# A change to a kernel

A Trainium2 kernel in raw Bass. Each change is traced through the code before it is run; then its result is given, and at the end why.

## The inputs

From the reference program:

~~~python
D_MODEL = 1024
BATCH = 1
SEQ = 512
DEPTH = 1
DEC_BATCH = 8
DEC_SEQ = 1
PAST_LEN = 4096
PAGE_SIZE = 128
HG_HEADS = 8
HG_FDIM = 64
HG_IDIM = 64
HG_W = HG_HEADS * HG_FDIM
HG_IW = HG_HEADS * HG_IDIM
RET_HEADS = 4
RET_DK = 128
RET_DV = 128
RET_QW = RET_HEADS * RET_DK
RET_VW = RET_HEADS * RET_DV
D_FF = 2816
CONV_W = 3
PLE_DIM = 256
CHUNK = 64
ROPE_BASE = 10000.0
EPS = 1e-6
IN_SPLITS = (HG_W, HG_W, HG_IW, HG_IW, RET_QW, RET_QW, RET_VW, RET_VW, D_MODEL, D_MODEL)
IN_COLS = 2 * HG_W + 2 * HG_IW + 2 * RET_QW + 2 * RET_VW + 2 * D_MODEL
kernel_name = 'hybrid_hgrn2_retention_convffn_step'
_drawn_inputs = setup_inputs
def setup_inputs(seed: int = 0) -> dict:
    key = jax.random.key(seed)
    ks = jax.random.split(key, 24)
    def nrm(k, shape, scale):
        return jax.random.normal(k, shape, jnp.float32) * scale
    def gain(k, shape):
        return 1.0 + 0.05 * jax.random.normal(k, shape, jnp.float32)
    return {
        'x_prompt': nrm(ks[0], (BATCH, SEQ, D_MODEL), 1.0),
        'x_sample': nrm(ks[1], (DEC_BATCH, DEC_SEQ, D_MODEL), 1.0),
        'state_hgrn': nrm(ks[2], (DEPTH, DEC_BATCH, HG_HEADS, HG_FDIM, HG_IDIM), 0.5),
        'state_ret': nrm(ks[3], (DEPTH, DEC_BATCH, RET_HEADS, RET_DK, RET_DV), 1.0),
        'state_conv': nrm(ks[4], (DEPTH, DEC_BATCH, CONV_W - 1, D_FF), 1.0),
        'p_prompt': nrm(ks[5], (DEPTH, BATCH, SEQ, PLE_DIM), 1.0),
        'p_sample': nrm(ks[6], (DEPTH, DEC_BATCH, DEC_SEQ, PLE_DIM), 1.0),
        'lb_logits': nrm(ks[7], (DEPTH + 1, HG_W), 0.5),
        'w_in': nrm(ks[8], (DEPTH, D_MODEL, IN_COLS), D_MODEL ** -0.5),
        'g_mix': gain(ks[9], (DEPTH, D_MODEL)),
        'g_hg_out': gain(ks[10], (DEPTH, HG_IW)),
        'g_ret_out': gain(ks[11], (DEPTH, RET_VW)),
        'w_br_hg': nrm(ks[12], (DEPTH, HG_IW, D_MODEL), HG_IW ** -0.5),
        'w_br_ret': nrm(ks[13], (DEPTH, RET_VW, D_MODEL), RET_VW ** -0.5),
        'w_out': nrm(ks[14], (DEPTH, D_MODEL, D_MODEL), D_MODEL ** -0.5),
        'g_ffn': gain(ks[15], (DEPTH, D_MODEL)),
        'w_up': nrm(ks[16], (DEPTH, D_MODEL, 2 * D_FF), D_MODEL ** -0.5),
        'conv_w': nrm(ks[17], (DEPTH, CONV_W, D_FF), CONV_W ** -0.5),
        'conv_b': nrm(ks[18], (DEPTH, D_FF), 0.01),
        'w_down': nrm(ks[19], (DEPTH, D_FF, D_MODEL), D_FF ** -0.5),
        'g_ple': gain(ks[20], (DEPTH, D_MODEL)),
        'w_ple': nrm(ks[21], (DEPTH, PLE_DIM, D_MODEL), PLE_DIM ** -0.5),
        'w_ple_gate': nrm(ks[22], (DEPTH, D_MODEL, D_MODEL), D_MODEL ** -0.5),
        'g_final': gain(ks[23], (D_MODEL,)),
    }
def setup_inputs(seed=0):
    import zlib
    import numpy as np
    out = dict(_drawn_inputs(seed))
    spreads = {}
    factors = {'g_hg_out': 3.11, 'g_ret_out': 3.579, 'conv_b': 8.0, 'g_ple': 26.488}
    for name, (base, spread) in spreads.items():
        noise = np.random.default_rng([zlib.crc32(name.encode()), seed]).standard_normal(out[name].shape)
        drawn = base * np.exp(spread * noise) if base else spread * noise
        out[name] = __import__('jax').numpy.asarray(drawn.astype(out[name].dtype))
    for name, factor in factors.items():
        out[name] = (out[name] * factor).astype(out[name].dtype)
    return out
~~~

## The kernel

This version passes the check below. Parts that the changes do not touch are left out, as marked.

~~~python
import concourse.bass as bass
from concourse import mybir
from contextlib import ExitStack
NT = 512
NS = 8
TT = NT + NS
HT = TT // 2
DM = 1024
DC = DM // 128
CH = 128
NCH = NT // CH
LV = 7
# ... lines 13 to 16 left out
WMAX = FC // 2 * 128
# ... lines 18 to 25 left out
    def __init__(self, eng, sem, after=None):
        self.eng, self.sem, self.base, self.k, self.it, self.per = eng, sem, 0, 0, 0, 0
        self.after = after
    def loop(self, it, per):
        self.base, self.k, self.it, self.per = self.base + self.k, 0, it, per
    def end(self, rounds):
        assert self.k == self.per, (self.k, self.per)
        self.base, self.k, self.it, self.per = self.base + rounds * self.per, 0, 0, 0
# ... lines 34 to 39 left out
def hybrid_layer(nc, x_prompt, x_sample, state_hgrn, state_ret, state_conv, p_prompt, p_sample,
# ... lines 41 to 44 left out
    fp, fr, u32 = mybir.dt.float32, mybir.dt.float32r, mybir.dt.uint32
    ALU, ACT = mybir.AluOpType, mybir.ActivationFunctionType
    MUL, ADD, SUB = ALU.mult, ALU.add, ALU.subtract
# ... lines 48 to 50 left out
    win_v, wbh_v, wbr_v, wout_v = tiles(w_in), tiles(w_br_hg), tiles(w_br_ret), tiles(w_out)
    wup_v, wdn_v, wpl_v, wpg_v = tiles(w_up), tiles(w_down), tiles(w_ple), tiles(w_ple_gate)
    COL = {n: i for n, i in zip(("hq", "hf", "hi", "hg", "rq", "rk", "rv", "rg"), range(0, 32, 4))}
    COL.update(ga=32, gb=40)
# ... lines 55 to 57 left out
    def at(name, shape, off, dt=fp):
        size = 4
        for n in shape[1:]:
            size *= n
        assert off + size <= 212832, (name, off + size)
        return nc.alloc_sbuf_tensor_at(name, shape, dt, offset=base + off)
# ... lines 64 to 75 left out
    raw = [r(f"raw{i}", [128, WMAX]) for i in range(2)]
    whi = [r(f"whi{i}", [128, WMAX], fr) for i in range(2)]
    wlo = [r(f"wlo{i}", [128, WMAX], fr) for i in range(2)]
# ... lines 79 to 84 left out
    ones128 = r("ones128", [128, 128])
    ones1024 = r("ones1024", [128, 128])
    vc = r("vc", [128, 136])
    lbt = r("lbt", [128, 6, 4])
    eps = r("eps", [128, 1])
    ssx = r("ssx", [128, 8])
    ot = r("ot", [128, 512])
    ident = cst[:, offs["ident"]:offs["ident"] + 128]
# ... lines 93 to 102 left out
    xah = r("xah", [128, DC, TT], fr)
    xal = r("xal", [128, DC, TT], fr)
# ... lines 105 to 120 left out
    AR0 = r.at
# ... lines 122 to 144 left out
    r = Region(T0, r.at)
# ... lines 146 to 150 left out
    ktk = at("ktk", [128, 512], r.at)
    sgf = r("sgf", [128, TT])
    rst = r("rst", [128, 4, 128])
    ss = at("ss", [128, 8, 64], r.at)
    zq = [at(f"zq{i}", [128, 4, 2, CH // 2], o)
          for i, o in enumerate((T0 + 10400, r.at + 2048, r.at - 2048, T0 + 3 * TT * 4))]
    rsm = r("rsm", [128, 8, 128])
# ... lines 158 to 168 stand in the diff
    ahl = at("ahl", [128, 4, TT], G0, fr)
    arh = at("arh", [128, 4, TT], G0 + 8 * TT * 4, fr)
    arl = at("arl", [128, 4, TT], AG0, fr)
    A0, B0, H0 = 49152, 49152 + 91520, 49152 + 91520 + 33280
    r = Region(A0, B0)
# ... lines 174 to 176 left out
    xbh = r("xbh", [128, DC, TT], fr)
    xbl = r("xbl", [128, DC, TT], fr)
    r = Region(H0, 212832)
    hT = r("hT", [128, DC, TT])
# ... lines 181 to 202 left out
    yT = r("yT", [128, DC, TT])
    ytok = r("ytok", [128, 5, DM])
    rt = r("rt", [128, 5])
    ctx = ExitStack()
    with ctx:
        def sem(name):
            return ctx.enter_context(nc.semaphore(name))
        acc = [ctx.enter_context(nc.psum_tensor(f"acc{i}", [128, 2, 512], fp)) for i in range(2)]
        lvb = ctx.enter_context(nc.psum_tensor("lvb", [128, 2, 512], fp))
        ob = ctx.enter_context(nc.psum_tensor("ob", [128, 512], fp))
        mb = ctx.enter_context(nc.psum_tensor("mb", [128, 512], fp))
# ... lines 214 to 219 stand in the diff
        lv_full = sem("lv_full")
        zq_ready = sem("zq_ready")
        sc_full = sem("sc_full")
        merged = sem("merged")
        lv_free = [sem(f"lv_free{i}") for i in range(2)]
        misc_full = sem("misc_full")
        misc_free = sem("misc_free")
        ident_loaded = sem("ident_loaded")
        const_loaded = sem("const_loaded")
        vec_loaded = sem("vec_loaded")
        x_loaded = [sem(f"x_loaded{i}") for i in range(5)]
        set_up = sem("set_up")
# ... lines 232 to 241 stand in the diff
        lb_exp = sem("lb_exp")
        xt_stored = sem("xt_stored")
        sig_ready = sem("sig_ready")
        f_done = sem("f_done")
        swapped = sem("swapped")
# ... lines 247 to 305 left out
        def unit(sec, k, it):
            return it * 4 + (SEC[sec][0] + k)
        def parts(sec, k, it, per=4):
            return it * per + (SEC[sec][1] + k)
        def tidx(sec, k, it, per=4):
            return it * (per // 2) + (SEC[sec][2] + k) // 2
        def two(ap):
            return ap.rearrange("p (a b) -> p a b", a=2)
        def ps2(t, lo=0, hi=128):
            return acc[t % 2][lo:hi, :, 0:HT]
        def m4(ap):
# ... lines 317 to 324 stand in the diff
            xp = x_prompt[0].rearrange("(i p) n -> p i n", p=128)
            sp.dma_start(xtok[0:NS, 4, :], x_sample[:, 0, :]).then_inc(x_loaded[4], 16)
            for i in range(NCH):
                sp.dma_start(xtok[:, i, :], xp[:, i, :]).then_inc(x_loaded[i], 16)
            for src, b, row in ((g_mix[0], 0, 8), (lb_logits, 0, 0), (g_ffn[0], 0, 16), (g_ple[0], 0, 24),
                                (g_final, 0, 32), (g_hg_out[0], 0, 40), (g_ret_out[0], 0, 44),
                                (conv_w[0], 1, 0), (conv_b[0], 1, 66)):
                rows = src.rearrange("(c p) -> c p", p=128) if len(src.shape) == 1 \
                    else src.rearrange("i (c p) -> (i c) p", p=128)
                sp.dma_start(vrow[row:row + rows.shape[0], b, :], rows).then_inc(vec_loaded, 16)
            def load(sec, k, it, srcs):
                u = unit(sec, k, it)
                sp.wait_ge(lo_ready, u + 1)
                if len(srcs) == 1:
                    n = (srcs[0].shape[1] + 1) // 2
                    srcs = [srcs[0][:, 0:n], srcs[0][:, n:]]
                at0 = 0
                for src in srcs:
                    n = src.shape[1]
                    dst = raw[k % 2][:, at0 * 128:(at0 + n) * 128].rearrange("p (c n) -> p c n", n=128)
                    sp.dma_start(dst, src).then_inc(raw_loaded[k % 2], 16)
                    at0 += n
            for sec, names in (("A", ("hq", "hf")), ("V", ("hi", "hg"))):
# ... lines 348 to 355 stand in the diff
                for k, n in enumerate(("rq", "rk", "rv", "rg")):
                    load("B", k, it, [win_v[:, :, it + COL[n], :]])
            with sp.Fori(0, 4) as it:
                for k in range(4):
                    load("C", k, it, [win_v[:, :, it * 2 + (COL["ga" if k % 2 == 0 else "gb"] + k // 2), :]])
            with sp.Fori(0, 2) as it:
                for k in range(4):
                    load("D", k, it, [wbh_v[:, :, it * 4 + k, :], wbr_v[:, :, it * 4 + k, :]])
            sp.wait_ge(h_loaded, 16)
            sp.dma_start(ptok[:, 0:NCH, :], p_prompt[0, 0].rearrange("(i p) n -> p i n", p=128)).then_inc(p_loaded, 16)
            sp.dma_start(ptok[0:NS, 4, :], p_sample[0, :, 0, :]).then_inc(p_loaded, 16)
            sp.dma_start(conv_sample[0, :, 0, :], state_conv[0, :, 1, :]).then_inc(stored, 16)
            with sp.Fori(0, 2) as it:
# ... lines 369 to 376 left out
            for it in range(2):
                for k in range(4):
                    load("H", k, it, [wpg_v[:, :, it * 4 + k, :], wpl_v[:, :, it * 4 + k, :]])
                if it == 0:
                    for b in range(2):
                        sp.wait_ge(lv_free[b], L_H // 2)
                    sp.dma_start(conv_prompt[0, 0], csr[0:2, :]).then_inc(stored, 16)
                    sp.dma_start(conv_sample[0, :, 1, :], csr[2:10, :]).then_inc(stored, 16)
            yp = y_prompt[0].rearrange("(i p) n -> p i n", p=128)
            for i in range(5):
                for b in range(2):
                    sp.wait_ge(y_scaled[b], i + 1)
                if i < NCH:
                    sp.dma_start(yp[:, i, :], ytok[:, i, :]).then_inc(stored, 16)
                else:
                    sp.dma_start(y_sample[:, 0, :], ytok[0:NS, 4, :]).then_inc(stored, 16)
            sp.wait_ge(xt_stored, 16)
            sp.wait_ge(ss_stored, 80)
            sp.wait_ge(rsm_stored, 80)
            sp.wait_ge(stored, 16 * 11)
        @block.tensor
        def _(pe):
            def taken():
                pe.sem_inc(pe_passed, 1)
            def level(n):
                return lvb[:, n % 2, :]
            def wait_level(base, k, it, per):
                pe.wait_ge(lv_free[k % 2], it * (per // 2) + (base + k) // 2)
            def wait_misc(base, k, it, per):
                pe.wait_ge(misc_free, it * per + (base + k))
            def product(sec, k, it, slot, tile, chunks, w0, xh, xl, first=True, last=True, tper=4,
                        wait_unit=True, chunk_wait=None, into=None):
                if wait_unit:
                    pe.wait_ge(hi_ready, unit(sec, k, it) + 1)
                    pe.wait_ge(lo_ready, unit(sec, k, it) + 3)
                if first and into is None:
                    pe.wait_ge(acc_free[tile % 2], tidx(sec, tile, it, tper))
                sums = acc[tile % 2] if into is None else into
                n = len(chunks)
                for i, c in enumerate(chunks):
                    if chunk_wait:
                        chunk_wait(c)
                    w = slice((w0 + i) * 128, (w0 + i + 1) * 128)
                    for q, (wt, xx) in enumerate(((whi, xh), (whi, xl), (wlo, xh))):
                        for b in range(2):
                            mm = pe.matmul(sums[:, b, 0:HT], wt[slot][:, w],
                                           xx[:, c, b * HT:(b + 1) * HT],
                                           start=first and i == 0 and q == 0,
                                           stop=last and i == n - 1 and q == 2)
# ... lines 426 to 490 stand in the diff
                    mm = pe.transpose(lvb[:, 0, i * 128:(i + 1) * 128], hiT[:, i * 128:(i + 1) * 128], ident)
                mm.then_inc(v_full, 1)
                pe.transpose(lvb[0:NS, 1, 0:128], hiT[:, NT:TT], ident).then_inc(v_full, 1)
            for it in range(2):
                for k in range(4):
                    if it == 0 and k == 0:
                        def columns_split(c):
                            if c == 4:
                                pe.wait_ge(lo_ready, 3)
# ... lines 500 to 516 stand in the diff
                    if k % 2:
                        pe.wait_ge(acc_free[0], tidx("V", k - 1, it) + 1)
                        pe.wait_ge(v_taken, it * 4 + k)
                        v_transposes()
            def scores(use, it):
                levels = [l for l in (2 * use, 2 * use + 1) if l < LV]
# ... lines 523 to 525 left out
                if use == 3:
                    for c in range(4):
                        for r in range(2):
                            rows = slice(64 * r, 64 * r + 64)
# ... lines 530 to 541 left out
            def halves(k, it, between):
                product("B", k, it, k % 2, k, range(4), 0, xah, xal, last=False)
                between()
                product("B", k, it, k % 2, k, range(4, 8), 4, xah, xal, first=False, wait_unit=False)
            with pe.Fori(0, 4) as it:
# ... lines 547 to 557 left out
                mm.then_inc(misc_full, 1)
# ... lines 559 to 573 left out
                mm.then_inc(misc_full, 1)
                def head_squares():
                    pe.wait_ge(sq_ready, it + 1)
                    wait_misc(M_B, 2, it, 4)
                    pe.matmul(mb[:], blk64, sq[:], start=True, stop=True).then_inc(misc_full, 1)
# ... lines 579 to 589 left out
                mm.then_inc(misc_full, 1)
# ... lines 591 to 651 left out
            with pe.Fori(0, 2) as it:
                for k in range(4):
                    product("E", k, it, k % 2, k, C8, 0, xah, xal,
                            chunk_wait=(lambda c: pe.wait_ge(mix_lo, c + 2)) if k == 0 else None)
# ... lines 656 to 675 left out
            def half_sum(k, it):
                if k < 2:
                    pe.wait_ge(ac_lo, FC // (2 - k) + 1)
                product("G", k, it, k % 2, k // 2, range(11 * (k % 2), 11 * (k % 2) + 11), 0, ach, acl,
                        first=k % 2 == 0, last=k % 2 == 1, tper=2)
# ... lines 681 to 694 left out
            def wait_bank(n):
                pe.wait_ge(lv_free[n % 2], L_Y // 2 + n // 2)
            def y_tile(j, n):
# ... lines 698 to 703 left out
                mm.then_inc(lv_full, 1)
            for j in range(DC):
# ... lines 706 to 711 left out
                if j == 1:
                    for b in range(2):
                        pe.wait_ge(lv_free[b], L_Y // 2)
                product("H", k, it, k % 2, 2 * k, C8, 0, xbh, xbl, tper=8,
                        chunk_wait=wait_tile if j == 0 else None, into=lvb if j == 1 else None)
                product("H", k, it, k % 2, 2 * k + 1, range(2), 8, pxh, pxl, tper=8, wait_unit=False)
# ... lines 718 to 734 left out
            token_sums(tg, True).then_inc(misc_full, 1)
            y_tile(7, 7)
        @block.scalar
        def _(act):
            step = Steps(act, act_s)
            act.sem_inc(ss_stored, 16)
            act.sem_inc(rsm_stored, 16)
            def taken():
                act.sem_inc(act_passed, 1)
            def hi(sec, k, it, size=None):
                act.wait_ge(raw_loaded[k % 2], it * 64 + 32 * ((SEC[sec][0] + k) // 2 + 1))
                n = size or SIZE[sec]
                act.activation(whi[k % 2][:, 0:n], raw[k % 2][:, 0:n], ACT.Copy).then_inc(hi_ready, 1)
            def done(sec, k, it, per=4):
                act.wait_ge(part_done, parts(sec, k, it, per) + 1)
            def ahead(sec, k, it, nxt=None):
                if k < 2:
                    hi(sec, k + 2, it)
                elif nxt is None:
                    hi(sec, k - 2, it + 1)
                else:
                    hi(nxt, k - 2, 0)
            act.dma_start(cst[:, 0:offs["cos"]], consts[:, 0:offs["cos"]]).then_inc(ident_loaded, 16)
            act.wait_ge(set_up, 4)
            act.activation(ssx[:, 5:6], eps[:], ACT.Sqrt)
# ... lines 760 to 779 stand in the diff
            act.sem_inc(v_taken, 1)
            for it in range(2):
                for k in range(4):
                    done("A", k, it)
                    ahead("A", k, it, "V" if it else None)
# ... lines 785 to 791 left out
            def branch_hi(t, it, n):
                act.wait_ge(a_done, it + (n + 1))
                taken()
                act.activation(chunk(t, it), m4(ot[:]), ACT.Copy).then_inc(ah_hi, 1)
            def pad_queries(l, it):
# ... lines 797 to 801 left out
                for p in range(2):
                    rows = slice(64 * p, 64 * p + 64)
                    src = lq[l % 4][rows].rearrange("k c (b two h) -> k c b two h", two=2, h=hb)[:, :, :, 1, :]
                    dst = zq[l % 4][rows, :, p, :].rearrange("k c (b h) -> k c b h", h=hb)
                    ins = act.activation(dst, src, ACT.Copy)
                ins.then_inc(zq_ready, 1)
            for it in range(2):
                for k in range(4):
                    done("V", k, it)
                    ahead("V", k, it)
                    if k % 2 == 0:
                        act.wait_ge(v_full, it * 4 + (k + 1))
                        act.activation(two(hiT[:]), ps2(0), ACT.Copy).then_inc(acc_free[0], 1)
                    else:
# ... lines 816 to 818 left out
                        cols = slice(it * 256 + 128 * (k // 2), it * 256 + 128 * (k // 2) + 128)
                        act.activation(vhg[:, :, cols], m4(lvb[:, 0, :]), ACT.Copy).then_inc(v_taken, 1)
                        act.wait_ge(v_full, it * 4 + (k + 2))
                        taken()
                        act.activation(v8h[:, cols], lvb[0:NS, 1, 0:128], ACT.Copy).then_inc(v_taken, 1)
# ... lines 824 to 827 left out
            act.activation(ones128r[:], ones128[:], ACT.Copy).then_inc(sums_ready, 1)
            act.wait_ge(v_taken, 9)
            act.dma_start(vs_dram[0], v8h[:]).then_inc(vs_stored, 16)
            def hgrn_chunk(it, last=False):
                act.wait_ge(misc_full, it * 4 + (M_B - 2))
                taken()
                act.activation(vst[:], vhg[:, it, :], ACT.Copy).then_inc(vst_ready, 1)
                act.wait_ge(ss_stored, it * 16 + 16)
                act.wait_ge(misc_full, it * 4 + M_B)
# ... lines 837 to 840 left out
                for k, scale in ((0, 1.0), (1, KSCALE)):
# ... lines 842 to 847 left out
                    if k == 0:
                        act.wait_ge(vs_stored, 16)
                        for h2 in range(2):
                            v = vs_dram[0, :, bass.ds(it * 128 + 64 * h2, 64)]
                            act.dma_start(vb[64 * h2:64 * h2 + 64, 0:512].rearrange("k (b v) -> k b v", b=NS),
                                          v.unsqueeze(0).broadcast_to([64, NS, 64])).then_inc(vb_loaded, 16)
# ... lines 854 to 969 left out
            def ffn(it, nxt=None, first=False):
                for k in range(4):
# ... lines 972 to 977 left out
                    if k % 2 == 0:
# ... lines 979 to 981 left out
                        act.activation(cv[:, 0:NT], ab[k // 2][:, 0:NT], ACT.Identity,
                                       scale=vc[:, bass.ds(it * 2 + (48 + k // 2), 1)],
                                       bias=vc[:, bass.ds(it * 2 + (48 + 3 * FC + k // 2), 1)]).then_inc(c_first, 1)
# ... lines 985 to 989 left out
                    else:
                        act.wait_ge(act_ready, it * 2 + (k // 2 + 2))
                        taken()
                        act.activation(ach[:, it * 2 + k // 2, :], gg[:], ACT.Copy).then_inc(ac_hi, 1)
# ... lines 994 to 997 left out
            def down(it, nxt=None):
                for k in range(4):
# ... lines 1000 to 1003 left out
                    if nxt and k < 3:
                        w = min(512, FF - 2 * k * 512)
                        act.wait_ge(lv_full, L_S + 2 * k + 1)
                        act.activation(csr[:, 2 * k * 512:2 * k * 512 + w], lvb[0:10, 0, 0:w],
                                       ACT.Copy).then_inc(lv_free[0], 1)
# ... lines 1009 to 1013 left out
            def y_copy(j, n):
                act.wait_ge(lv_full, L_Y + n + 1)
                act.activation(ytok[:, 0:NCH, j * 128:(j + 1) * 128], m4(lvb[:, 0, :]), ACT.Copy)\
                    .then_inc(lv_free[0], 1)
            for j in range(DC):
# ... lines 1019 to 1031 left out
                act.activation(yT[:, j, :], hT[:, j, :], ACT.Copy, scale=vc[:, 32 + j:33 + j]).then_inc(y_ready, 1)
# ... lines 1033 to 1036 left out
            act.wait_ge(misc_full, M_G + 1)
            act.activation(rt[:, 0:4], mb[:, 0:4], ACT.Sqrt, bias=eps[:])
            act.activation(rt[0:NS, 4:5], mb[0:NS, 4:5], ACT.Sqrt, bias=eps[0:NS]).then_inc(misc_free, 1)
            act.wait_ge(rt_ready, 1)
            act.wait_ge(lv_free[1], L_Y // 2 + 3)
            act.wait_ge(ys_taken, 1)
            for i in range(5):
                n = 128 if i < 4 else NS
                act.activation(ytok[0:n, i, 0:YSPLIT], ytok[0:n, i, 0:YSPLIT], ACT.Copy,
                               scale=rt[0:n, i:i + 1]).then_inc(y_scaled[0], 1)
        @block.vector
        def _(dve):
            def taken():
# ... lines 1050 to 1055 stand in the diff
                dve.wait_ge(hi_ready, unit(sec, k, it) + 1)
                n = SIZE[sec]
                dve.tensor_tensor(wlo[k % 2][:, 0:n], raw[k % 2][:, 0:n], whi[k % 2][:, 0:n].bitcast(fp),
                                  SUB).then_inc(lo_ready, 1)
            def done(sec, k, it, per=4):
                dve.wait_ge(part_done, parts(sec, k, it, per) + 1)
            def ahead(sec, k, it, nxt=None):
                if k < 2:
                    lo(sec, k + 2, it)
                elif nxt is None:
                    lo(sec, k - 2, it + 1)
# ... lines 1067 to 1120 stand in the diff
            step(dve.tensor_tensor(lbt[:, 3, :], lbt[:, 1, :], lbt[:, 5, :], MUL))
            step(dve.tensor_scalar(lbt[:, 4, :], lbt[:, 3, :], -1.0, 1.0, MUL, ADD))
# ... lines 1123 to 1128 stand in the diff
                    j = it * 2 + k // 2
                    if k % 2 == 0:
                        dve.wait_ge(sig_ready, it * 2 + (k // 2 + 1))
                        dve.tensor_tensor(two(qT[:, j, :]), ps2(0), two(sg[k // 2][:]), MUL).then_inc(acc_free[0], 1)
                    else:
                        dve.wait_ge(acc_free[1], tidx("A", k, it) + 1)
                        dve.tensor_scalar(fT[:, j, :], sgf[:], lbt[:, 4, bass.ds(it * 2 + k // 2, 1)],
                                          lbt[:, 3, bass.ds(it * 2 + k // 2, 1)], MUL, ADD).then_inc(f_done, 1)
            with dve.Fori(0, 2) as it:
                for k in range(4):
                    done("V", k, it)
                    ahead("V", k, it)
# ... lines 1141 to 1148 left out
            def merge(use, it):
                for n in (2 * use, 2 * use + 1):
# ... lines 1151 to 1153 left out
                    if n == LV:
                        dve.copy_predicated(
                            sfull[:], ident.bitcast(u32).unsqueeze(1).broadcast_to([128, 8, CH]),
                            lvb[:, 1, 0:8].unsqueeze(2).broadcast_to([128, 8, CH])).then_inc(merged, 1)
                        continue
                    hb = 1 << n
                    dst = sfull[:].rearrange("s e (b two h) -> s e b two h", two=2, h=hb)
                    on = msk[:, n * 64:(n + 1) * 64].rearrange("s (b h) -> s b h", h=hb).unsqueeze(1)\
                        .broadcast_to([128, 8, 64 // hb, hb])
                    src = lvb[:, n % 2, :].rearrange("s (e b h) -> s e b h", e=8, h=hb)
                    dve.copy_predicated(dst[:, :, :, 1, :], on, src).then_inc(merged, 1)
            def rotate(dst, k, it):
                step(dve.tensor_tensor(xs[k][:], xs[k][:], sinT, MUL))
                dve.wait_ge(acc_free[k], tidx("B", k, it) + 1)
                dve.tensor_tensor(dst, dst, xs[k][:], ADD).then_inc(rot_done, 1)
            def chunk(t, c):
                return t[:, :, bass.ds(c * CH, CH)]
            def gate_outputs(gate, it, n, per=1):
                step(dve.reciprocal(rs[:], rs[:]))
                dve.wait_ge(ah_lo, it * per + (n + 1))
                dve.tensor_tensor(ot[:], ob[:], rs[:], MUL).then_inc(o_free, 1)
                dve.wait_ge(o_free, it + (n + 2))
                dve.tensor_tensor(m4(ot[:]), m4(ot[:]), chunk(gate, it), MUL).then_inc(a_done, 1)
            def branch_lo(t_lo, t_hi, it, n):
                dve.wait_ge(ah_hi, it + (n + 1))
                dve.tensor_tensor(chunk(t_lo, it), m4(ot[:]), chunk(t_hi, it).bitcast(fp), SUB).then_inc(ah_lo, 1)
# ... lines 1180 to 1235 left out
            with dve.Fori(0, 4) as it:
# ... lines 1237 to 1264 left out
                cols = qT[:, it, NT:TT], qr[:, it, NT:TT]
# ... lines 1266 to 1338 left out
            def ffn(it, nxt=None, first=False):
                for k in range(4):
# ... lines 1341 to 1361 left out
                    else:
# ... lines 1363 to 1366 left out
                        dve.tensor_tensor(acl[:, j, :], gg[:], ach[:, j, :].bitcast(fp), SUB).then_inc(ac_lo, 1)
# ... lines 1368 to 1373 left out
            def down(it, nxt=None):
                for k in range(4):
# ... lines 1376 to 1381 left out
                    if nxt and k < 3:
                        n = 2 * k + 1
                        w = min(512, FF - n * 512)
                        dve.wait_ge(lv_full, L_S + n + 1)
                        dve.tensor_copy(csr[:, n * 512:n * 512 + w], lvb[0:10, 1, 0:w]).then_inc(lv_free[1], 1)
# ... lines 1387 to 1390 left out
            def y_copy(j, n):
                dve.wait_ge(lv_full, L_Y + n + 1)
                dve.tensor_copy(ytok[:, 0:NCH, j * 128:(j + 1) * 128], m4(lvb[:, 1, :])).then_inc(lv_free[1], 1)
            for j in range(DC):
# ... lines 1395 to 1410 left out
                if j == 4:
                    dve.tensor_copy(ytok[0:NS, 4, 0:512], ob[0:NS, :]).then_inc(ys_taken, 1)
            dve.wait_ge(h_new, DC + 1)
            dve.tensor_tensor(tg[:], hT[:, DC - 1, :], hT[:, DC - 1, :], MUL).then_inc(sq_last, 1)
            dve.wait_ge(misc_free, M_G + 1)
            dve.reciprocal(rt[:, 0:4], rt[:, 0:4])
            dve.reciprocal(rt[0:NS, 4:5], rt[0:NS, 4:5]).then_inc(rt_ready, 1)
            dve.wait_ge(rt_ready, 1)
            dve.wait_ge(lv_free[0], L_Y // 2 + 4)
            dve.wait_ge(lv_full, L_Y + 8)
            for i in range(5):
                n = 128 if i < 4 else NS
                if i < 4:
                    last, from_sbuf = lvb[:, 1, i * 128:(i + 1) * 128], 896
                else:
                    last, from_sbuf = ob[0:NS, :], 512
                dve.tensor_scalar(ytok[0:n, i, YSPLIT:from_sbuf], ytok[0:n, i, YSPLIT:from_sbuf], rt[0:n, i:i + 1],
                                  None, MUL)
                dve.tensor_scalar(ytok[0:n, i, from_sbuf:], last, rt[0:n, i:i + 1], None, MUL).then_inc(y_scaled[1], 1)
        @block.gpsimd
        def _(pool):
            def taken():
                pool.sem_inc(pool_passed, 1)
            step = Steps(pool, pool_s, taken)
            for first in (act_ready, ssq_ready):
# ... lines 1436 to 1441 stand in the diff
            def first_level(c):
                step(pool.tensor_tensor(lk[0][:], one[:].unsqueeze(2).broadcast_to([128, 4, CH]), chunk(fT, c), SUB))
                pool.tensor_tensor(lq[0][:], chunk(qT, c), chunk(fT, c), MUL)
                pool.tensor_tensor(qk[:], chunk(qT, c), lk[0][:], MUL).then_inc(prep, 1)
            def next_level(l, c=None):
# ... lines 1447 to 1464 left out
            def outer(k, w, n):
                pool.wait_ge(vb_loaded, n)
                v = vb[:, 0:NS * w].rearrange("k (b v) -> k b v", b=NS)
                pool.tensor_tensor(v, v, k.unsqueeze(2).broadcast_to([128, NS, w]), MUL).then_inc(outer_ready, 1)
# ... lines 1469 to 1478 left out
            def hgrn(it, last=False):
# ... lines 1480 to 1484 left out
                pool.wait_ge(misc_free, it * 4 + M_B)
                taken()
                pool.tensor_tensor(qz[:], qT[:, it, NT:TT].unsqueeze(1).broadcast_to([128, 2, NS]),
                                   headsel.unsqueeze(2).broadcast_to([128, 2, NS]), MUL).then_inc(smp_staged, 1)
# ... lines 1489 to 1509 left out
            with pool.Fori(0, 4) as it:
                pool.wait_ge(misc_free, it * 4 + M_C)
# ... lines 1512 to 1558 left out
def shape_tables():
# ... lines 1560 to 1579 left out
    offs, at = {}, 0
# ... lines 1581 to 1613 left out
~~~

## The check

Each version is built for the chip and then run in the instruction-level simulator with its race detector on. The run must end, and the outputs must be finite and agree with the reference within bounds. A version can fail by a data race, a semaphore race, a deadlock, NaN or inf, wrong values, a read of memory that it has not written, or a refusal by the build. The simulator fills memory that was never written with NaN and refuses most reads of bytes that still belong to an earlier tile.

## Change 1, to the kernel above

~~~diff
--- before.py
+++ after.py
@@ -158,11 +158,14 @@
     sqh = r("sqh", [128, 512], fr)
     r = Region(G0, 212832)
     xtok = at("xtok", [128, 5, DM], G1)
-    xnr = r("xnr", [128, 5, DM])
+    xnr = r("xnr", [128, DM])
+    xn = r("xn", [128, DC, NT])
     dg = r("dg", [NS, NS])
     vrow = r("vrow", [128, 2, 128])
     xstg = at("xstg", [128, DC, TT], AR0)
     xsm = at("xsm", [128, DC, NS], AR0 + 16640 + 2048)
+    rbt = at("rbt", [128, NCH, 128], AR0 + 16640 + 2048 + 256)
+    bcs = at("bcs", [128, NCH, 128], AR0 + 16640 + 2048 + 256 + 2048)
     gab = at("gab", [128, 2 * DC, TT], G1)
     assert G1 + 16 * TT * 4 <= AG0
     ahh = at("ahh", [128, 4, TT], G0 + 4 * TT * 4, fr)
@@ -214,6 +217,7 @@
         raw_loaded = [sem(f"raw_loaded{i}") for i in range(2)]
         hi_ready = sem("hi_ready")
         lo_ready = sem("lo_ready")
+        hi_half = sem("hi_half")
         lo_half = sem("lo_half")
         part_done = sem("part_done")
         acc_free = [sem(f"acc_free{i}") for i in range(2)]
@@ -232,10 +236,15 @@
         x_sq = sem("x_sq")
         x_root = sem("x_root")
         x_scale = sem("x_scale")
+        x_raw = sem("x_raw")
+        x_copied = [sem(f"x_copied{i}") for i in range(2)]
+        x_rows = sem("x_rows")
+        x_spread = sem("x_spread")
+        spread_copied = sem("spread_copied")
+        x_first = sem("x_first")
         x_norm = sem("x_norm")
         xs_ready = sem("xs_ready")
         x_diag = sem("x_diag")
-        x_tile = sem("x_tile")
         xa_hi = sem("xa_hi")
         xa_lo = sem("xa_lo")
         vec_ready = sem("vec_ready")
@@ -317,8 +326,11 @@
             return ap.rearrange("p (a b) -> p a b", a=4)
         def state(h2):
             return sbd[64 * h2:64 * h2 + 64, :, 64 * h2:64 * h2 + 64]
-        def x_bank(j):
-            return (ob[:], acc[1][:, 0, :], acc[1][:, 1, :], lvb[:, 0, :], lvb[:, 1, :], mb[:])[j % 6]
+        def raw_bank(n):
+            return (lvb[:, 0, :], lvb[:, 1, :], acc[1][:, 0, :], acc[1][:, 1, :],
+                    lvb[:, 0, :], lvb[:, 1, :], ob[:], mb[:])[n]
+        def spread_bank(i):
+            return acc[0][:, 0, i * 128:(i + 1) * 128]
         block = ctx.enter_context(nc.Block())
         @block.sync
         def _(sp):
@@ -348,8 +360,8 @@
                 with sp.Fori(0, 2) as it:
                     for k in range(4):
                         load(sec, k, it, [win_v[:, :, it * 2 + (COL[names[k % 2]] + k // 2), :]])
-            for b in range(2):
-                sp.wait_ge(lv_free[b], 4)
+            sp.wait_ge(x_copied[0], 7)
+            sp.wait_ge(x_copied[1], 1)
             sp.wait_ge(misc_free, 1)
             sp.dma_start(xt_dram, xstg[:]).then_inc(xt_stored, 16)
             with sp.Fori(0, 4) as it:
@@ -426,65 +438,59 @@
                 if last or len(chunks) == FC // 2:
                     mm.then_inc(part_done, 1)
             C8 = range(DC)
-            def keep_busy(n):
+            def keep_busy(n, bank=ob):
                 for _ in range(n):
-                    pe.matmul(acc[0][:, 0, 0:128], ones128[:], ones1024[:], start=True, stop=True)
+                    pe.matmul(bank[:, 0:128], ones128[:], ones1024[:], start=True, stop=True)
             pe.wait_ge(set_up, 2)
             keep_busy(5)
             pe.wait_ge(ident_loaded, 16)
             pe.wait_ge(x_loaded[4], 16)
             for j in range(DC):
-                mm = pe.transpose(mb[:, j * 8:j * 8 + 8], xtok[0:NS, 4, j * 128:(j + 1) * 128],
+                mm = pe.transpose(acc[0][:, 1, j * 8:j * 8 + 8], xtok[0:NS, 4, j * 128:(j + 1) * 128],
                                   ident[0:NS, 0:NS])
             mm.then_inc(misc_full, 1)
             keep_busy(1)
             def raw_rows(n):
                 i = n // 2
                 pe.wait_ge(x_loaded[i], 16)
-                pe.wait_ge(lv_free[n % 2], n // 2)
+                if n in (4, 5):
+                    pe.wait_ge(x_copied[n % 2], 1)
                 for q in range(4):
                     j = 4 * (n % 2) + q
-                    mm = pe.transpose(level(n)[:, q * 128:(q + 1) * 128], xtok[:, i, j * 128:(j + 1) * 128], ident)
-                mm.then_inc(lv_full, 1)
-            for n in range(4):
-                raw_rows(n)
-                if n in (1, 2):
-                    keep_busy(1)
+                    mm = pe.transpose(raw_bank(n)[:, q * 128:(q + 1) * 128], xtok[:, i, j * 128:(j + 1) * 128], ident)
+                mm.then_inc(x_raw, 1)
+            def spread(i):
+                pe.wait_ge(x_rows, i + 1)
+                if i in (1, 2):
+                    pe.wait_ge((spread_copied, x_scale)[i - 1], (1, 2)[i - 1])
+                if i == 3:
+                    pe.wait_ge(x_scale, 3)
+                pe.matmul(spread_bank(i), rbt[:, i, :], ident, start=True, stop=True).then_inc(x_spread, 1)
+            raw_rows(0)
+            raw_rows(1)
             pe.wait_ge(x_diag, 1)
             pe.wait_ge(misc_free, 1)
-            pe.matmul(mb[:, 0:NS], ones1024[0:NS, :], dg[0:NS, 0:NS], start=True, stop=True).then_inc(misc_full, 1)
-            def vectors():
-                pe.wait_ge(vec_loaded, 16 * 9)
-                pe.wait_ge(misc_free, 2)
-                pe.transpose(mb[:, 0:48], vrow[0:48, 0, :], ident[0:48, 0:48])
-                pe.transpose(mb[:, 48:136], vrow[0:88, 1, :], ident[0:88, 0:88]).then_inc(misc_full, 1)
-            def x_columns(i, j):
-                return pe.transpose(x_bank(j)[:, i * 128:(i + 1) * 128], xnr[:, i, j * 128:(j + 1) * 128], ident)
-            for i in range(NCH):
-                if i == 2:
-                    vectors()
-                if i == NCH - 1:
-                    keep_busy(2)
-                pe.wait_ge(x_norm, i + 1)
-                for j in range(5):
-                    if i == 0 and j >= 3:
-                        if j == 4:
-                            keep_busy(2)
-                        pe.wait_ge(lv_free[j - 3], 2)
-                    mm = x_columns(i, j)
-                    if i == NCH - 1:
-                        mm.then_inc(x_tile, 1)
+            pe.matmul(acc[0][:, 1, 64:64 + NS], ones1024[0:NS, :], dg[0:NS, 0:NS],
+                      start=True, stop=True).then_inc(misc_full, 1)
+            spread(0)
+            raw_rows(2)
+            raw_rows(3)
+            keep_busy(2)
+            spread(1)
+            raw_rows(4)
+            raw_rows(5)
+            pe.wait_ge(vec_loaded, 16 * 9)
+            pe.wait_ge(misc_free, 2)
+            pe.transpose(acc[0][:, 1, 72:120], vrow[0:48, 0, :], ident[0:48, 0:48])
+            pe.transpose(acc[0][:, 1, 120:208], vrow[0:88, 1, :], ident[0:88, 0:88]).then_inc(misc_full, 1)
+            raw_rows(6)
+            raw_rows(7)
+            spread(2)
             pe.wait_ge(misc_free, 3)
-            for i in range(NCH):
-                mm = x_columns(i, 5)
-            mm.then_inc(x_tile, 1)
-            keep_busy(5)
-            def late_columns():
-                for j in range(6, DC):
-                    pe.wait_ge(xa_lo, j - 6 + 2)
-                    for i in range(NCH):
-                        mm = x_columns(i, j)
-                    mm.then_inc(x_tile, 1)
+            keep_busy(4, acc[0][:, 1, :])
+            spread(3)
+            keep_busy(6, acc[0][:, 1, :])
+            pe.sem_inc(lv_full, 8)
             pe.sem_inc(v_full, 1)
             def v_transposes():
                 for i in range(NCH):
@@ -500,17 +506,12 @@
                             pe.wait_ge(xa_lo, c + 2)
                         pe.wait_ge(hi_ready, 1)
                         pe.wait_ge(lo_half, 1)
-                        product("A", 0, 0, 0, 0, range(2), 0, xah, xal, last=False, wait_unit=False,
-                                chunk_wait=columns_split)
-                        late_columns()
-                        product("A", 0, 0, 0, 0, range(2, DC), 2, xah, xal, first=False, wait_unit=False,
-                                chunk_wait=columns_split)
+                        product("A", 0, 0, 0, 0, C8, 0, xah, xal, wait_unit=False, chunk_wait=columns_split)
                     else:
+                        if it == 0 and k == 1:
+                            pe.wait_ge(x_copied[0], 3)
                         product("A", k, it, k % 2, k, C8, 0, xah, xal)
-                    if it == 0:
-                        raw_rows(k + 4)
-            for b in range(2):
-                pe.wait_ge(lv_free[b], 4)
+            pe.wait_ge(x_copied[0], 7)
             with pe.Fori(0, 2) as it:
                 for k in range(4):
                     product("V", k, it, k % 2, k, C8, 0, xah, xal)
@@ -760,20 +761,32 @@
             for q, i in enumerate((4, 0, 1, 2, 3)):
                 n = 128 if i < 4 else NS
                 act.wait_ge(x_loaded[i], 16)
-                act.activation(xnr[0:n, i, :], xtok[0:n, i, :], ACT.Square,
+                act.activation(xnr[0:n, :], xtok[0:n, i, :], ACT.Square,
                                accum_out=ssx[0:n, i:i + 1]).then_inc(x_sq, 1)
                 act.wait_ge(x_sq, q + 1)
                 act.activation(ssx[0:n, i:i + 1], ssx[0:n, i:i + 1], ACT.Sqrt, bias=eps[0:n],
                                scale=1.0 / DM).then_inc(x_root, 1)
+                if i == 1:
+                    act.wait_ge(x_raw, 2)
+                    act.activation(xstg[:, 4:8, 0:128], m4(raw_bank(1)), ACT.Copy).then_inc(x_copied[1], 1)
+                    act.wait_ge(x_spread, 1)
+                    act.activation(bcs[:, 0, :], spread_bank(0), ACT.Copy).then_inc(spread_copied, 1)
             act.dma_start(cst[:, offs["cos"]:], consts[:, offs["cos"]:]).then_inc(const_loaded, 16)
             act.dma_start(msk[:], masks).then_inc(const_loaded, 16)
-            hi("A", 0, 0)
-            act.wait_ge(xs_ready, 1)
-            act.activation(xah[:, :, NT:TT], xsm[:], ACT.Copy).then_inc(xa_hi, 1)
+            for h in range(2):
+                cols = slice(h * 512, h * 512 + 512)
+                act.wait_ge(raw_loaded[0], 16 * (h + 1))
+                act.activation(whi[0][:, cols], raw[0][:, cols], ACT.Copy).then_inc(hi_ready if h else hi_half, 1)
+            act.wait_ge(x_spread, 4)
+            act.activation(bcs[:, 3, :], spread_bank(3), ACT.Copy).then_inc(spread_copied, 1)
+            act.wait_ge(x_first, 1)
             for j in range(DC):
-                act.wait_ge(x_tile, j + 1)
-                act.activation(xah[:, j, 0:NT], x_bank(j), ACT.Copy,
+                act.wait_ge(x_norm, (4, 4, 5, 5, 7, 7, 7, 7)[j])
+                act.activation(xah[:, j, 0:NT], xn[:, j, :], ACT.Copy,
                                scale=vc[:, 8 + j:9 + j]).then_inc(xa_hi, 1)
+                if j == 0:
+                    act.wait_ge(xs_ready, 1)
+                    act.activation(xah[:, :, NT:TT], xsm[:], ACT.Copy).then_inc(xa_hi, 1)
             hi("A", 1, 0)
             act.wait_ge(vec_ready, 1)
             act.activation(lbt[:, 1:3, :], lbt[:, 1:3, :], ACT.Exp).then_inc(lb_exp, 1)
@@ -1050,6 +1063,8 @@
                 dve.sem_inc(dve_passed, 1)
             step = Steps(dve, dve_s)
             dve.sem_inc(lo_ready, 2)
+            for b in range(2):
+                dve.sem_inc(lv_free[b], 4)
             for first in (*acc_free, rot_done, f_done, merged, o_free, ah_lo, mix_lo, ac_lo, h_new):
                 dve.sem_inc(first, 1)
             def lo(sec, k, it):
@@ -1067,54 +1082,65 @@
                 else:
                     lo(nxt, k - 2, 0)
             dve.wait_ge(misc_full, 1)
-            dve.tensor_copy(xstg[:, :, NT:TT], mb[:, 0:64].rearrange("p (a b) -> p a b", b=NS)).then_inc(misc_free, 1)
+            dve.tensor_copy(xstg[:, :, NT:TT], acc[0][:, 1, 0:64].rearrange("p (a b) -> p a b", b=NS)).then_inc(misc_free, 1)
             def x_copy(n):
-                dve.wait_ge(lv_full, n + 1)
+                dve.wait_ge(x_raw, n + 1)
                 h, i = n % 2, n // 2
-                dve.tensor_copy(xstg[:, 4 * h:4 * h + 4, i * 128:(i + 1) * 128], m4(lvb[:, h, :])).then_inc(lv_free[h], 1)
-            def token_scale(i, q):
-                n = 128 if i < 4 else NS
-                dve.wait_ge(x_root, q + 1)
-                dve.reciprocal(ssx[0:n, i:i + 1], ssx[0:n, i:i + 1]).then_inc(x_scale, 1)
-                dve.wait_ge(x_scale, q + 1)
-                if i < 4:
-                    dve.tensor_scalar(xnr[:, i, :], xtok[:, i, :], ssx[:, i:i + 1], None, MUL).then_inc(x_norm, 1)
-            token_scale(4, 0)
+                dve.tensor_copy(xstg[:, 4 * h:4 * h + 4, i * 128:(i + 1) * 128], m4(raw_bank(n))).then_inc(x_copied[0], 1)
+            def token_rows(i):
+                dve.wait_ge(x_root, i + 2)
+                dve.reciprocal(rbt[:, i, :], ssx[:, i:i + 1].broadcast_to([128, 128])).then_inc(x_rows, 1)
+            def normal(i, n, j0, j1):
+                dve.wait_ge(x_raw, 2 * i + n + 1)
+                dst = xn[:, 4 * n + j0:4 * n + j1, i * 128:(i + 1) * 128]
+                dve.tensor_tensor(dst, raw_bank(2 * i + n)[:, j0 * 128:j1 * 128].rearrange("p (a b) -> p a b", b=128),
+                                  bcs[:, i, :].unsqueeze(1).broadcast_to([128, j1 - j0, 128]),
+                                  MUL).then_inc(x_norm, 1)
+            def low_column(j):
+                dve.wait_ge(xa_hi, j + 1 + (j > 0))
+                dve.scalar_tensor_tensor(xal[:, j, 0:NT], xn[:, j, :], vc[:, 8 + j:9 + j],
+                                         xah[:, j, 0:NT].bitcast(fp), MUL, SUB).then_inc(xa_lo, 1)
+            def spread_copy(i):
+                dve.wait_ge(x_spread, i + 1)
+                dve.tensor_copy(bcs[:, i, :], spread_bank(i)).then_inc(x_scale, 1)
+                dve.wait_ge(x_scale, i + 1)
+            dve.wait_ge(x_root, 1)
+            dve.reciprocal(ssx[0:NS, 4:5], ssx[0:NS, 4:5]).then_inc(x_scale, 1)
+            dve.wait_ge(x_scale, 1)
             dve.tensor_scalar(dg[0:NS, 0:NS], ident[0:NS, 0:NS], ssx[0:NS, 4:5], float(DM), MUL, MUL).then_inc(x_diag, 1)
+            token_rows(0)
             x_copy(0)
-            token_scale(0, 1)
-            x_copy(1)
+            token_rows(1)
+            dve.wait_ge(misc_full, 2)
+            dve.tensor_tensor(xsm[:], acc[0][:, 1, 64:64 + NS].unsqueeze(1).broadcast_to([128, DC, NS]),
+                              xstg[:, :, NT:TT], MUL).then_inc(misc_free, 1)
+            spread_copy(1)
+            normal(1, 0, 0, 4)
             x_copy(2)
-            token_scale(1, 2)
-            x_copy(3)
-            dve.wait_ge(misc_full, 2)
-            dve.tensor_tensor(xsm[:], mb[:, 0:NS].unsqueeze(1).broadcast_to([128, DC, NS]), xstg[:, :, NT:TT],
-                              MUL).then_inc(misc_free, 1)
-            token_scale(2, 3)
-            token_scale(3, 4)
+            token_rows(2)
             dve.wait_ge(misc_full, 3)
-            dve.tensor_copy(vc[:], mb[:, 0:136]).then_inc(misc_free, 1)
+            dve.tensor_copy(vc[:], acc[0][:, 1, 72:208]).then_inc(misc_free, 1)
+            normal(1, 1, 0, 4)
+            spread_copy(2)
+            normal(2, 0, 0, 4)
+            token_rows(3)
             dve.wait_ge(misc_free, 3)
             dve.tensor_tensor(xsm[:], xsm[:], vc[:, 8:16].unsqueeze(2).broadcast_to([128, DC, NS]),
                               MUL).then_inc(xs_ready, 1)
-            def first_lo(h):
-                cols = slice(h * 512, h * 512 + 512)
-                dve.wait_ge(hi_ready, 1)
-                dve.tensor_tensor(wlo[0][:, cols], raw[0][:, cols], whi[0][:, cols].bitcast(fp), SUB)\
-                    .then_inc(lo_ready if h else lo_half, 1)
-            first_lo(0)
-            dve.wait_ge(xa_hi, 1)
+            dve.wait_ge(spread_copied, 2)
+            normal(3, 0, 0, 2)
+            normal(3, 0, 2, 4)
+            low_column(0)
+            dve.wait_ge(xa_hi, 2)
             dve.tensor_tensor(xal[:, :, NT:TT], xsm[:], xah[:, :, NT:TT].bitcast(fp), SUB).then_inc(xa_lo, 1)
-            for j in range(DC):
-                dve.wait_ge(xa_hi, j + 2)
-                dve.scalar_tensor_tensor(xal[:, j, 0:NT], x_bank(j), vc[:, 8 + j:9 + j],
-                                         xah[:, j, 0:NT].bitcast(fp), MUL, SUB).then_inc(xa_lo, 1)
-                if j == 1:
-                    first_lo(1)
+            normal(2, 1, 0, 4)
+            normal(3, 1, 0, 4)
+            for j in range(1, DC):
+                low_column(j)
+            x_copy(3)
             step(dve.tensor_tensor(lbt[:, 0, :], vc[:, 0:4], vc[:, 4:8], ALU.max))
             step(dve.tensor_tensor(lbt[:, 1, :], vc[:, 0:4], lbt[:, 0, :], SUB))
             dve.tensor_tensor(lbt[:, 2, :], vc[:, 4:8], lbt[:, 0, :], SUB).then_inc(vec_ready, 1)
-            lo("A", 1, 0)
             dve.wait_ge(lb_exp, 1)
             step(dve.tensor_tensor(lbt[:, 5, :], lbt[:, 1, :], lbt[:, 2, :], ADD))
             step(dve.reciprocal(lbt[:, 5, :], lbt[:, 5, :]))
@@ -1123,6 +1149,8 @@
             for it in range(2):
                 for k in range(4):
                     done("A", k, it)
+                    if it == 0 and k == 0:
+                        dve.wait_ge(lo_ready, 4)
                     ahead("A", k, it, "V" if it else None)
                     if it == 0:
                         x_copy(k + 4)
@@ -1436,6 +1464,21 @@
                 pool.sem_inc(first, 1)
             for t, v in ((ones128, 1.0 / 128), (ones1024, 1.0 / DM), (eps, EPS), (ssx, 1.0), (sbd, 0.0), (one, 1.0)):
                 pool.memset(t[:], v).then_inc(set_up, 1)
+            pool.wait_ge(x_copied[0], 1)
+            pool.wait_ge(x_copied[1], 1)
+            pool.wait_ge(spread_copied, 1)
+            pool.tensor_tensor(xn[:, :, 0:128], xstg[:, :, 0:128],
+                               bcs[:, 0, :].unsqueeze(1).broadcast_to([128, DC, 128]),
+                               MUL).then_inc(x_first, 1)
+            for h in range(2):
+                cols = slice(h * 512, h * 512 + 512)
+                pool.wait_ge(hi_ready if h else hi_half, 1)
+                pool.tensor_tensor(wlo[0][:, cols], raw[0][:, cols], whi[0][:, cols].bitcast(fp), SUB)\
+                    .then_inc(lo_ready if h else lo_half, 1)
+            pool.wait_ge(hi_ready, 2)
+            pool.wait_ge(lo_ready, 3)
+            pool.tensor_tensor(wlo[1][:, 0:1024], raw[1][:, 0:1024], whi[1][:, 0:1024].bitcast(fp), SUB)\
+                .then_inc(lo_ready, 1)
             pool.wait_ge(const_loaded, 32)
             def chunk(t, c):
                 return t[:, :, bass.ds(c * CH, CH)]
~~~

### Trace

1. The hunks, in the diff's order.
 - SBUF: `xnr` shrinks to `[128, DM]`; `xn [128, DC, NT]`, `rbt` and `bcs` are new, the last two at `AR0 + 18944` and `AR0 + 20992`.
 - Semaphores: `hi_half`, `x_raw`, `x_copied[2]`, `x_rows`, `x_spread`, `spread_copied` and `x_first` are added; `x_tile` goes.
 - Helpers: `raw_bank` and `spread_bank` replace `x_bank`.
 - SP: the store of `xstg` waits on `x_copied` instead of `lv_free`.
 - PE: raw transposes go to eight banks; `spread(i)` broadcasts token scales; `keep_busy` uses `ob` by default; `lv_full` is bumped by 8; product A,0 is whole; A,1 waits `x_copied[0] >= 3`.
 - ACT: copies raw bank 1 and spreads 0 and 3, makes `whi[0]` in halves, then scales `xn`.
 - DVE: bumps `lv_free` by 4, then a new order of copies, `normal` and `low_column`; waits `lo_ready >= 4` before the first `ahead`.
 - Pool: `xn` for token tile 0, both halves of `wlo[0]`, and `wlo[1]`.

2. Space. Old `xnr` took 5·1024·4 = 20480 bytes; new `xnr` 4096 plus `xn` 8·512·4 = 16384 is again 20480, so `dg` and `vrow` do not move. `xsm` is 8·8·4 = 256 bytes, so `rbt` starts at its end, and `bcs` 2048 bytes later. The layout beyond `AR0` is left out. `bcs` is last read by `normal(3, 1, 0, 4)`, early in DVE's stream.

3. PE `acc[0]`, bank 1. Sample transposes fill 0:64; DVE reads and increments `misc_free` to 1. The `dg` product waits for 1, the vectors wait for 2, and `keep_busy(4, acc[0][:, 1, :])` follows `pe.wait_ge(misc_free, 3)`. Each write follows the previous read.

4. `acc[0]`, bank 0. Can a spread collide with the read of the one before? `spread(1)` waits `spread_copied >= 1`, ACT's read of spread 0. `spread(2)` waits `x_scale >= 2`: the sample reciprocal gives 1, `spread_copy(1)` gives 2. `spread(3)` waits 3, from `spread_copy(2)`. ACT reads spread 3 and sets `spread_copied` to 2; DVE waits for that 2 before `low_column(0)`, and PE's first product waits `xa_lo >= 2` at c = 0. That closes the reuse by product A,0.

5. Raw banks. Tiles 4 and 5 reuse `lvb`: tile 4 waits `x_copied[0] >= 1` (DVE's `x_copy(0)`), tile 5 waits `x_copied[1] >= 1` (ACT's copy of bank 1). Tiles 2 and 3 sit in `acc[1]`; DVE's increments run 0, 2, 3, so A,1's wait for 3 covers `x_copy(3)` and the `normal` reads before it. Tiles 4 to 7 are copied in the A loop, bringing the count to 7; PE waits 7 before V, and SP waits 7 and 1. Tile 6 follows the `keep_busy` writes to `ob` on the same engine, in program order.

6. Are new buffers written before they are read? `rbt[:, i]` is made by `token_rows(i)`, which waits `x_root >= i + 2`; roots run sample, 0, 1, 2, 3, so the offset is right. With every column of `rbt[:, i, :]` equal to r[t], the product with `ident` gives r[t] at column t on every partition. `bcs[:, 1]` and `[:, 2]` are written by DVE with a wait on `x_scale`; `bcs[:, 3]` is covered by `spread_copied >= 2`; `bcs[:, 0]` is read by Pool after `spread_copied >= 1`. Pool's `xstg` columns come from `x_copy(0)` and ACT's copy, both waited for. Pool touches only SBUF.

7. `x_norm` counts: (1,0)=1, (1,1)=2, (2,0)=3, (3,0) first half=4, second half=5, (2,1)=6, (3,1)=7. ACT waits 4,4,5,5,7,7,7,7, so columns 0–1 need 4, 2–3 need 5, and 4–7 need 7. Tile 0 comes by `x_first`. `xa_hi` is column 0, sample, columns 1–7; `low_column` waits 1, then j + 2; the sample waits 2. DVE's reads of its own `xn` writes go through ACT's `xa_hi`. These agree.

8. Cycle search. ACT at i = 1 waits `x_raw >= 2` and `x_spread >= 1`. PE meets these after `x_diag`, `misc_free >= 1` and `x_rows >= 1`; DVE supplies them from `x_root` 1 and 2, already issued by ACT. DVE then needs spread 1, which needs `spread_copied >= 1`, from ACT. The vectors need `misc_free >= 2`, already issued. ACT waits `x_spread >= 4`, then `x_first`; Pool's `x_first` needs only earlier events. Pool's `wlo[1]` waits `hi_ready >= 2`, which ACT gives after its columns, and those need nothing from `wlo[1]`. No cycle appears.

9. `lo_ready` has two producers. DVE adds 2 at its start; Pool's increments follow `x_copied[0] >= 1`, which comes later on DVE. Pool makes 3 and 4; DVE's next comes after `dve.wait_ge(lo_ready, 4)`. Their order is fixed. SP refills `raw[0]` at 3 and `raw[1]` at 4, after Pool's reads.

10. The early `lv_free` and `lv_full` bumps restore the totals 4, 4 and 8 that removed waits gave; banks are guarded by `x_copied` until V.

11. ACT's new half loop: `act.wait_ge(raw_loaded[0], 16 * (h + 1))`. Who increments? `load("A", 0, 0, ...)` has one source of 8 chunks; `n = (8 + 1) // 2 = 4`, so it becomes two transfers, 512 columns each, both with `.then_inc(raw_loaded[k % 2], 16)`. SP issues them back to back with no wait between: the wait `lo_ready >= u + 1` stands before both. Both are in flight on one semaphore that can reach 32.

12. Does 16 mean the first half has landed? The Trainium skill's DMA page says each participating engine posts its own +1 and that, with two DMAs in flight sharing a semaphore, a wait for the first's count can pass on the second's early completions. For example, 12 from the first transfer and 4 from the second make 16, while columns 0:512 still lack some data. The same page says completion is not FIFO per issuing engine, so SP's issue order does not save it.

13. Is anything else ordering the first half before ACT reads it? Before the loop, ACT's waits concern `x_loaded`, `x_sq`, `x_raw` and `x_spread`; none tracks `raw[0]`. The replaced `hi("A", 0, 0)` waited for 0·64 + 32·(0 + 1) = 32 if A's unit base is 0, as `load` and the literal `hi_ready` waits imply: the full total, unambiguous. At h = 1 the wait is 32 and is sound. At h = 0, 16 is half of an unordered total.

14. Weighing. Banks, counts, values and order of the new normalisation close, the riskiest bank reuse by `spread_copied >= 2` before `low_column(0)`. The one fault is the wait for 16 on `raw_loaded[0]`, which increments from either of two concurrent transfers can meet. It is met at ACT's first weight conversion. A lucky schedule gives right numbers, but a detector that looks at which increments may satisfy a wait would report a semaphore race; the unordered read of `raw[0]` is its consequence.

Verdict before the run: it fails with a semaphore race (chance of passing: 14 in 100).

### Result

The version failed with a semaphore race.

~~~text
SemaphoreRace: Activation (I-4447) waits for semaphore $100 raw_loaded0 >= 16, which can be met by SP (I-202) (incremented it to 16) and also by SP (I-207) (incremented it to 32): on hardware the wait may pass after either.
~~~

## Trying a fix

Steps 11 to 13 found it: I-4447 is the h = 0 wait for 16 on raw_loaded0; I-202 and I-207 are the two half transfers. Both halves need the full 32, since the transfers sit in a loop body that cannot give the first one its own semaphore.

~~~diff
--- before.py
+++ after.py
@@ -776,5 +776,5 @@
             for h in range(2):
                 cols = slice(h * 512, h * 512 + 512)
-                act.wait_ge(raw_loaded[0], 16 * (h + 1))
+                act.wait_ge(raw_loaded[0], 32)
                 act.activation(whi[0][:, cols], raw[0][:, cols], ACT.Copy).then_inc(hi_ready if h else hi_half, 1)
             act.wait_ge(x_spread, 4)
~~~

At 32 both transfers have landed, and the next load of raw[0] waits for lo_ready 3, which Pool gives only after both conversions, so no later increment can meet the wait. The second wait is then already met. No count or buffer changes, and SP issues these loads without needing ACT, so no cycle is added. The remaining risk is a second fault in the new normalisation or in a left-out line, hidden by the early stop. Chance of passing: 83 in 100.

The patched version passed the check.

The race is gone in the simulator; the patched version was not run on a chip. The patch cures the fault with more order than needed: the first half's conversion gives up its overlap with the second transfer. The reason given, a loop body that "cannot give the first one its own semaphore", is false: `with sp.Fori(0, 2) as it:` could be unrolled, as `load("H", ...)` is, and a first-half semaphore added there.

## Why change 1 failed

The deciding rule is on the Trainium skill's DMA page: when two DMAs in flight share a semaphore, the later one's early engine completions can fill the earlier one's count. The page reports stale reads from this on trn2, so a chip could convert stale `raw[0]` bytes (not run). The same split stood in the earlier passing kernel, where `hi` waited for multiples of 32, so each wait needed both transfers.

The trace in hindsight. Step 12 decided it, applying the shared-semaphore warning to the two transfers found in step 11.

Step 1 is false in "raw transposes go to eight banks": `raw_bank` has eight entries but six distinct banks, because entries 4 and 5 repeat `lvb`, as step 5 itself uses. Step 13's list of ACT's earlier waits omits the printed `act.wait_ge(set_up, 4)`, which does not track `raw[0]` either. Step 8 is inexact in taking `misc_free >= 1` from `x_root`: DVE gives it after `misc_full` reaches 1, which needs nothing from ACT's roots. It is also inexact in placing both of ACT's waits after `x_diag`: PE gives `x_raw >= 2` in `raw_rows(1)`, before its wait on `x_diag`. Step 10 is false in saying that removed waits gave the totals 4, 4 and 8: they came from the removed increments, `.then_inc(lv_free[h], 1)` in `x_copy` and `.then_inc(lv_full, 1)` in `raw_rows`.

Step 13's 32 rests on `SEC`, whose definition is left out, and step 2 leaves the layout beyond `AR0` open. The patched version keeps the banks, counts and normalisation of steps 3 to 10, so the simulator accepts them; the chip is not settled by that.

To carry over. When a change makes a consumer start after part of a load, check whether the partial count can be filled by another increment of the same semaphore. Each part that is waited for separately needs its own semaphore, unless the other increments are ordered after the wait or after the increments that it counts.
